# A change to a kernel

A Trainium2 kernel in raw Bass. Each change is traced through the code before it is run; then its result is given, and at the end why.

## The inputs

From the reference program:

~~~python
D_MODEL = 1024
BATCH = 1
SEQ = 2048
DEPTH = 1
CHUNK = 64
MEM_LEN = 256
D_CONV = 3 * D_MODEL // 8
CONV_K = 31
D_POOL = 3 * D_MODEL // 8
POOL_WINDOWS = (2, 4, 8, 16)
N_POOL_GROUPS = len(POOL_WINDOWS)
POOL_GROUP = D_POOL // N_POOL_GROUPS
D_MEM = D_MODEL - D_CONV - D_POOL
N_MEM_HEADS = 4
MEM_HEAD_DIM = D_MEM // N_MEM_HEADS
D_MIX = D_CONV + D_POOL + D_MEM
D_IN = 2 * D_CONV + D_POOL + D_MEM
D_FF = 11 * D_MODEL // 4
FFN_K = 3
LN_EPS = 1e-5
DEEPNORM_ALPHA = (2.0 * DEPTH) ** 0.25
DEEPNORM_BETA = (8.0 * DEPTH) ** -0.25
kernel_name = "hybrid_conv_pool_memxattn_deepnorm_encoder"
_drawn_inputs = setup_inputs
def setup_inputs(seed: int = 0) -> dict:
    key = jax.random.key(seed)
    ks = jax.random.split(key, 24)
    f32 = jnp.float32
    nrm = lambda k, shape, s: jax.random.normal(k, shape, f32) * s
    L = DEPTH
    return {
        "x": nrm(ks[0], (BATCH, SEQ, D_MODEL), 1.0),
        "mem": nrm(ks[1], (BATCH, MEM_LEN, D_MODEL), 1.0),
        "ln0_g": 1.0 + nrm(ks[2], (D_MODEL,), 0.02),
        "ln0_b": nrm(ks[3], (D_MODEL,), 0.02),
        "w_in": nrm(ks[4], (L, D_MODEL, D_IN), D_MODEL ** -0.5),
        "conv_w": nrm(ks[5], (L, CONV_K, D_CONV), CONV_K ** -0.5),
        "conv_b": nrm(ks[6], (L, D_CONV), 0.02),
        "conv_ln_g": 1.0 + nrm(ks[7], (L, D_CONV), 0.02),
        "conv_ln_b": nrm(ks[8], (L, D_CONV), 0.02),
        "pool_w": nrm(ks[9], (L, N_POOL_GROUPS, POOL_GROUP, POOL_GROUP), POOL_GROUP ** -0.5),
        "pool_scale": 1.0 + nrm(ks[10], (L, D_POOL), 0.1),
        "w_mk": nrm(ks[11], (L, D_MODEL, D_MEM), D_MODEL ** -0.5),
        "w_mv": nrm(ks[12], (L, D_MODEL, D_MEM), D_MODEL ** -0.5 * DEEPNORM_BETA),
        "w_out": nrm(ks[13], (L, D_MIX, D_MODEL), D_MIX ** -0.5 * DEEPNORM_BETA),
        "ln1_g": 1.0 + nrm(ks[14], (L, D_MODEL), 0.02),
        "ln1_b": nrm(ks[15], (L, D_MODEL), 0.02),
        "w_up": nrm(ks[16], (L, D_MODEL, 2 * D_FF), D_MODEL ** -0.5),
        "ffn_conv_w": nrm(ks[17], (L, FFN_K, 2 * D_FF), FFN_K ** -0.5),
        "ffn_conv_b": nrm(ks[18], (L, 2 * D_FF), 0.02),
        "w_down": nrm(ks[19], (L, D_FF, D_MODEL), D_FF ** -0.5 * DEEPNORM_BETA),
        "ln2_g": 1.0 + nrm(ks[20], (L, D_MODEL), 0.02),
        "ln2_b": nrm(ks[21], (L, D_MODEL), 0.02),
    }
def setup_inputs(seed=0):
    import zlib
    import numpy as np
    out = dict(_drawn_inputs(seed))
    spreads = {}
    factors = {'mem': 3.846,
     'ln0_g': 2.669,
     'ln0_b': 2.992,
     'conv_b': 7.414,
     'conv_ln_g': 40.429,
     'conv_ln_b': 44.094,
     'w_mk': 4.455,
     'w_mv': 3.731,
     'ln1_g': 2.757,
     'ln1_b': 2.748,
     'ffn_conv_b': 6.926,
     'ln2_g': 8.744,
     'ln2_b': 8.128}
    for name, (base, spread) in spreads.items():
        noise = np.random.default_rng([zlib.crc32(name.encode()), seed]).standard_normal(out[name].shape)
        drawn = base * np.exp(spread * noise) if base else spread * noise
        out[name] = __import__('jax').numpy.asarray(drawn.astype(out[name].dtype))
    for name, factor in factors.items():
        out[name] = (out[name] * factor).astype(out[name].dtype)
    return out
~~~

## The kernel

This version passes the check below. Parts that the changes do not touch are left out, as marked.

~~~python
import concourse.bass as bass
from concourse import mybir
from collections import namedtuple
from contextlib import ExitStack
F32 = mybir.dt.float32
F32R = mybir.dt.float32r
ACT = mybir.ActivationFunctionType
ALU = mybir.AluOpType
AX = mybir.AxisListType
P = 128
D = 1024
SEQ = 2048
KT = D // P
D_CONV = D_POOL = 3 * D // 8
CONV_K = 31
POOL_WINDOWS = (2, 4, 8, 16)
POOL_GROUP = D_POOL // len(POOL_WINDOWS)
HEADS = 4
D_MEM = D - D_CONV - D_POOL
HEAD_DIM = D_MEM // HEADS
MEM = 256
# ... lines 22 to 24 left out
CT = D_CONV // P
QT = D_MEM // P
# ... lines 27 to 45 left out
GROUP = 16
PHASES = 8
HALF = SEQ // 2
LAGS = 5
POOL_LAGS = (2, 2, 2, 3)
CONV_GROUPS = D_CONV // GROUP
POOL_GROUPS = D_POOL // GROUP
CONV_PAIRS = CONV_GROUPS // 2
# ... lines 54 to 59 stand in the diff
    TT = CH // P
    RING = 6
    COLS = (512, 512, 384)
    with ExitStack() as ctx:
# ... lines 64 to 80 left out
        wb = ctx.enter_context(nc.psum_tensor("wb0", [P, 6, 512], F32))
# ... lines 82 to 116 left out
        def _(sp):
# ... lines 118 to 125 left out
            def load_w(i):
                part, k0, k1, slot, dst = pieces[i]
# ... lines 128 to 131 left out
                src = a["w_in"][k0 * P:k1 * P, columns(part)].rearrange("(k p) s -> p k s", p=P)
# ... lines 133 to 142 left out
            def store_rest(c):
# ... lines 144 to 147 left out
                for t in range(QT):
                    row = D_CONV + D_POOL + t * P
                    dst = mix_d[row:row + P, :].rearrange("p (r h q) -> p r h q", r=PHASES, h=2)[:, 4 * (c % 2):4 * (c % 2) + 4, c // 2, :]
# ... lines 151 to 358 left out
def mixing_phase(nc, a, x0_d, cp_d, mix_d, x1_d, xop_d, used):
    CH = 256
    NCH = SEQ // CH
    TT = CH // P
    MT = MEM // P
    NG = CONV_GROUPS + POOL_GROUPS
    NP = PAIRS_ALL
    LEAD = max(LAGS, max(POOL_LAGS)) - 1
    QS = SEQ // PHASES
    with ExitStack() as ctx:
        sb = lambda n, s, d=F32: ctx.enter_context(nc.sbuf_tensor(n, s, d))
        sem = lambda n: ctx.enter_context(nc.semaphore(n))
        wo_hi = sb("wout_hi", [P, KT, D], F32R)
        wo_lo = sb("wout_lo", [P, KT, D], F32R)
# ... lines 373 to 378 left out
        kt_hi = sb("keysT_hi", [P, QT, 2, MEM], F32R)
        kt_lo = sb("keysT_lo", [P, QT, 2, MEM], F32R)
        v_hi = sb("values_hi", [P, MT, HEADS, P], F32R)
        v_lo = sb("values_lo", [P, MT, HEADS, P], F32R)
        mc = sb("mix_in", [P, 2, KT, CH])
        prob = sb("probs", [P, TT, HEADS * MEM])
        xr = sb("x0_in", [P, 2, D])
        r1 = sb("x1_out", [P, 2, D])
# ... lines 387 to 391 left out
        cln = sb("conv_ln", [P, 2, CT])
        psc = sb("pool_scale", [P, CT])
        late = sb("x1_operands_out", [P, 4 * D])
        cb = sb("conv_bias", [P, CONV_GROUPS])
# ... lines 396 to 399 left out
        lead_x = sb("pool_edge_x", [P, PAIRS_ALL - CONV_PAIRS, 2, 2])
# ... lines 401 to 405 left out
        ps_s = ctx.enter_context(nc.psum_tensor("scores_ps", [P, 2, 512], F32))
        ps_t = ctx.enter_context(nc.psum_tensor("probT_ps", [P, 2, 512], F32))
        ps_o = ctx.enter_context(nc.psum_tensor("attn_ps", [P, 512], F32))
        ps_m = ctx.enter_context(nc.psum_tensor("moment_ps", [P, 512], F32))
        ps_y = ctx.enter_context(nc.psum_tensor("y_ps", [P, 2, 512], F32))
        gx_in = [sem(f"group_in{i}") for i in range(4)]
        gt_in = [sem(f"taps_in{i}") for i in range(2)]
        early1_in = sem("second_q_conv_loaded")
        edge_x = sem("pool_edge_input")
# ... lines 415 to 417 left out
        gt_lo = sem("taps_lo_done")
        gt_ok = sem("conv_bands_done")
        edge_step = sem("pool_edge_step")
        g_mm = sem("group_mm_done")
        g_out = sem("group_evac")
        g_fix = sem("pool_edge_done")
        g_stored = [sem(f"group_stored{i}") for i in range(4)]
        bias_in = sem("conv_bias_loaded")
        bands = sem("pool_bands_done")
# ... lines 427 to 431 left out
        land = [sem(f"prep_loaded{i}") for i in range(4)]
        prep_hi = sem("prep_hi")
        prep_lo = sem("prep_lo")
        prep_zero = sem("prep_zero")
        prep_mm = sem("prep_mm")
        prep_ev = sem("prep_evac")
        kv_lo = sem("kv_lo_done")
        wo_land = [sem(f"wout_loaded{i}") for i in range(4)]
        wo_h = sem("wout_hi_done")
        wo_l = sem("wout_lo_done")
# ... lines 442 to 459 left out
        o_lo = sem("attn_lo_done")
# ... lines 461 to 486 left out
        wo_more = late[:, 0:2 * D].rearrange("p (a d) -> p a d", a=2)
# ... lines 488 to 492 left out
        r_wv = mc[:, 1, :, :]
        memT_hi, memT_lo = mx_hi[:, 0, :, :], mx_lo[:, 0, :, :]
        wk_hi, wk_lo = mx_hi[:, 1, :, :], mx_lo[:, 1, :, :]
# ... lines 496 to 507 stand in the diff
        GX = 2 * (LEAD + QS)
        gx_l = wide_lo[:, BAND:BAND + 3 * GX].rearrange("p (n g q) -> p n g q", n=3, g=2)
        gx_h = wo_lo[:, 6:8, :].rearrange("p k d -> p (k d)")[:, 0:3 * GX].rearrange("p (n g q) -> p n g q", n=3, g=2)
        band_h = wo_hi[:, 6:8, :].rearrange("p k d -> p (k d)")[:, 0:sum(POOL_LAGS) * P].rearrange("p (n j) -> p n j", j=P)
# ... lines 512 to 518 stand in the diff
            for ci in range(CT)}
        pool_blocks = []
        for g in range(len(POOL_WINDOWS)):
            d0 = g * POOL_GROUP
            while d0 < (g + 1) * POOL_GROUP:
# ... lines 524 to 529 stand in the diff
                sp.dma_start(mc[:, s, k0:k1, u * P:(u + 1) * P], src).then_inc(landed, 16)
        def store_x1(sp, c, u):
            sp.wait_ge(x1_ready, c * TT + u + 1)
            sp.dma_start(x1_d[bass.ds(c * CH + u * P, P), :], r1[:, u, :]).then_inc(x1_stored[u], 16)
        def store_operands(sp, c):
# ... lines 535 to 539 left out
            for j, src in slots:
                sp.dma_start(xop_d[bass.ds(first + j * NCH * P, P), :], src.rearrange("p k t -> p (k t)")).then_inc(xop_stored, 16)
# ... lines 542 to 544 left out
            sp.dma_start(xr[:, u, :], x0_d[bass.ds(c * CH + u * P, P), :]).then_inc(x_loaded[u], 16)
        @block.sync
# ... lines 547 to 573 stand in the diff
                for t, p, n, d0, g in pool_blocks:
                    c0 = g * POOL_GROUP
                    sp.dma_start(r_pw[p:p + n, t, c0:c0 + POOL_GROUP], a["pool_wT"][g, d0:d0 + n, :]).then_inc(land[3], 16)
            tap_cols = (slice(0, TAPS_FIRST), slice(TAPS_FIRST, CONV_GROUPS))
            taps_src = a["conv_taps"].rearrange("p (n j) -> p n j", j=TAP_COLS)
            sp.dma_start(taps[:, tap_cols[0], :], taps_src[:, tap_cols[0], :]).then_inc(gt_in[0], 16)
# ... lines 580 to 584 left out
            for m in range(NP):
                if m + 4 < NP:
                    load_pair(m + 4)
                if m == 0:
                    sp.dma_start(r_memT, a["memT"].rearrange("(k p) m -> p k m", p=P)).then_inc(land[0], 16)
                if m == 1:
                    sp.dma_start(r_wk, a["w_mk"].rearrange("(k p) m -> p k m", p=P)).then_inc(land[1], 16)
                if m == 2:
                    sp.dma_start(psc[:, :], a["pool_scale"]).then_inc(land[3], 16)
                    load_pool_weights()
# ... lines 595 to 630 stand in the diff
            sp.wait_ge(prep_lo, 4)
            for u in range(TT):
# ... lines 633 to 664 left out
        def _(pool):
# ... lines 666 to 692 left out
            def link(ins):
                made[0] += 1
                ins.then_inc(bands, 1)
                pool.wait_ge(bands, made[0])
            rows = "p (c r) -> p c r"
            link(pool.memset(same, 1.0))
            same_cr = same.rearrange(rows, r=PHASES)
            link(pool.affine_select(out=same_cr, in_=same_cr, compare_op=ALU.is_ge, fill=0.0, base=0,
# ... lines 701 to 706 stand in the diff
                    band = band_raw[:, n, :].rearrange(rows, r=PHASES)
                    link(pool.affine_select(out=band, in_=same_cr, compare_op=ALU.is_ge, fill=0.0, base=PHASES * s,
                                            pattern=[[PHASES, GROUP], [1, PHASES]], channel_multiplier=-1))
# ... lines 710 to 724 left out
            def edge_link(ins):
                step[0] += 1
# ... lines 727 to 739 stand in the diff
            rstds(0, None)
            with pool.Fori(1, NCH) as c:
# ... lines 742 to 744 left out
        def _(pe):
            def scores(c, u):
# ... lines 747 to 756 left out
            def mean(c):
                pe.wait_ge(c_sum, c + 1)
                pe.matmul(ps_m[:, 0:CH], ones[:, :], csum[:, 0, :], start=True, stop=True).then_inc(c_mean, 1)
            def turn(c, u):
# ... lines 761 to 772 left out
            def turn_x1(c, u):
# ... lines 774 to 781 left out
            def variance(c):
                pe.wait_ge(c_sum2, c + 1)
                pe.matmul(ps_m[:, CH:2 * CH], ones[:, :], csum[:, 1, :], start=True, stop=True).then_inc(c_var, 1)
            def attend(c):
# ... lines 786 to 797 left out
            def project(c, s, n):
# ... lines 799 to 806 left out
                for k in range(KT):
                    for i, (w, x) in enumerate(exact_parts(mx_hi[:, s, k, tok], mx_lo[:, s, k, tok], wo_hi[:, k, cols], wo_lo[:, k, cols])):
                        last = pe.matmul(ps_y[:, b, :], w, x, start=(k == 0 and i == 0), stop=(k == KT - 1 and i == 2))
# ... lines 810 to 834 stand in the diff
                        for i, x in enumerate((h, l)):
                            last = pe.matmul(bank, band_h[:, first + s, :], x[:, :, cols], start=(s == 0 and i == 0), stop=(s == lags - 1 and i == 1))
                    last.then_inc(g_mm, 2)
            def keys():
                pe.wait_ge(prep_lo, 2)
# ... lines 840 to 871 left out
            for m in range(NP):
                pair(m)
                if m == 3:
# ... lines 875 to 908 stand in the diff
                scores(c, 1)
                unit(1)
                variance(c)
                turn(c, 0)
                unit(2)
                turn(c, 1)
                unit(3)
# ... lines 916 to 922 stand in the diff
            for n in range(2 * TT):
                project(NCH - 1, 1, n)
# ... lines 925 to 931 left out
        def _(act):
            def query_hi(c, s):
                if isinstance(c, int) and c == 0:
                    act.wait_ge(land[1], 48)
                elif isinstance(c, int) and c == 1:
                    act.wait_ge(early1_in, 16 * 2 * TT)
                else:
                    act.wait_ge(mc_loaded[s], 32 * (c // 2 + 1) if isinstance(c, int) else 16 * (c - s) + 32)
                act.wait_ge(s_ready, c * TT)
                act.activation(q_hi[:, :, :], mc[:, s, 2 * CT:KT, :], ACT.Copy).then_inc(q_h, 1)
            def pooled_hi(c, s):
                if isinstance(c, int) and c < 2:
                    act.wait_ge(mc_loaded[s], 16 * TT)
                if not (isinstance(c, int) and c < 2):
                    act.wait_ge(y_ready, (c - 1) * 2 * TT)
                act.activation(mx_hi[:, s, CT:2 * CT, :], mc[:, s, CT:2 * CT, :], ACT.Copy).then_inc(p_h, 1)
            def exps(c, u):
# ... lines 949 to 955 stand in the diff
                last.then_inc(s_exp, 1)
            def squares(c, s):
                act.wait_ge(c_dev, c + 1)
                act.activation(csq[:, :, :], mc[:, s, 0:CT, :], ACT.Square).then_inc(c_sq, 1)
            def deviation(c):
                act.wait_ge(c_var, c + 1)
                act.wait_ge(c_scl, c)
                act.activation(crs[:, :], ps_m[:, CH:2 * CH], ACT.Sqrt, bias=eps[:, :]).then_inc(c_std, 1)
            def swish(c, s):
                act.wait_ge(c_scl, c + 1)
                for t in range(CT):
                    last = act.activation(csq[:, t, :], mc[:, s, t, :], ACT.Silu, bias=cln[:, 1, t:t + 1], scale=cln[:, 0, t:t + 1])
                last.then_inc(c_act, 1)
                act.wait_ge(c_act, c + 1)
                act.activation(mx_hi[:, s, 0:CT, :], csq[:, :, :], ACT.Copy).then_inc(c_hi, 1)
            def turned_hi(c, u):
                for b in range(2):
                    act.wait_ge(t_ready, 2 * (c * TT + u) + b + 1)
                    if u == 0 and b == 0:
                        act.wait_ge(o_ready, c)
                    act.activation(pt_hi[:, 4 * b:4 * b + 4, u * P:(u + 1) * P], ps_t[:, b, :].rearrange("p (k t) -> p k t", k=4), ACT.Copy).then_inc(t_hi, 1)
            def attn_hi(c, s):
                act.wait_ge(o_ready, c + 1)
                act.activation(mx_hi[:, s, 2 * CT:KT, :], ps_o[:, :].rearrange("p (t s) -> p t s", t=QT), ACT.Copy).then_inc(o_hi, 1)
            def norm(c, u):
                act.wait_ge(ln_stats, c * TT + u + 1)
# ... lines 982 to 988 stand in the diff
            def pair_hi(m):
                act.wait_ge(gx_in[m % 4], 16 * (m // 4 + 1))
                if m >= 3:
                    act.wait_ge(g_mm, 2 * m - 4)
                act.activation(gx_h[:, m % 3, :, LEAD:LEAD + QS], gx_raw[:, m % 4, :, :], ACT.Copy).then_inc(gx_hi, 1)
# ... lines 994 to 1009 stand in the diff
                    first += lags
            def keys_out():
                for t in range(QT):
# ... lines 1013 to 1037 left out
            for m in range(NP):
# ... lines 1039 to 1041 left out
                if m == 1:
                    act.wait_ge(land[0], 16)
                    act.activation(memT_hi, r_memT, ACT.Copy).then_inc(prep_hi, 1)
                if m == 2:
# ... lines 1046 to 1093 stand in the diff
                    act.wait_ge(x1t_psum, c * 4 + u * 2 + b + 1)
                    if u == 0 and not (isinstance(c, int) and c == 0):
                        act.wait_ge(xop_stored, c * (16 * 7))
                    act.activation(xt[:, u, 4 * b:4 * b + 4, :], ps_t[:, b, :].rearrange("p (k t) -> p k t", k=4), ACT.Copy).then_inc(x1t_out, 1)
            def chunk(c, s, before, before2, after=True):
# ... lines 1099 to 1109 left out
                if before is not None:
                    norm(before, 0)
                swish(c, s)
                pooled_hi(c, s)
# ... lines 1114 to 1123 stand in the diff
            chunk(NCH - 2, 0, NCH - 3, NCH - 4)
            chunk(NCH - 1, 1, NCH - 2, NCH - 3, after=False)
            norm(NCH - 2, 1)
# ... lines 1127 to 1132 left out
        def _(dve):
            made = [0]
            def link(ins):
                made[0] += 1
                ins.then_inc(chain, 1)
                dve.wait_ge(chain, made[0])
# ... lines 1139 to 1141 left out
            def query_low(c, s):
                dve.wait_ge(q_h, c + 1)
                dve.tensor_tensor(q_lo[:, :, :], mc[:, s, 2 * CT:KT, :], q_hi[:, :, :].bitcast(F32), ALU.subtract).then_inc(q_l, 1)
            def conv_total(c, s):
                if isinstance(c, int) and c == 0:
                    dve.wait_ge(land[2], 48)
                link(dve.tensor_tensor(csum[:, 0, :], mc[:, s, 0, :], mc[:, s, 1, :], ALU.add))
                dve.tensor_tensor(csum[:, 0, :], csum[:, 0, :], mc[:, s, 2, :], ALU.add).then_inc(c_sum, 1)
            def query_lo(c, s):
                query_low(c, s)
                conv_total(c, s)
            def pooled_lo(c, s):
                dve.wait_ge(p_h, c + 1)
                dve.tensor_tensor(mx_lo[:, s, CT:2 * CT, :], mc[:, s, CT:2 * CT, :], mx_hi[:, s, CT:2 * CT, :].bitcast(F32), ALU.subtract).then_inc(p_l, 1)
            def maxima(c, u):
                dve.wait_ge(s_ready, c * TT + u + 1)
                link(dve.tensor_reduce(sm[:, u, 0:HEADS], ps_s[:, :, :].rearrange("p t (h m) -> p (t h) m", m=MEM), AX.X, ALU.max))
                dve.tensor_scalar(sm[:, u, HEADS:2 * HEADS], sm[:, u, 0:HEADS], -SCALE, None, ALU.mult).then_inc(s_max, 1)
            def normalise(c, u):
# ... lines 1161 to 1166 left out
            def deviations(c, s):
                dve.wait_ge(c_mean, c + 1)
                mean = ps_m[:, 0:CH].rearrange("p (o s) -> p o s", o=1).to_broadcast((P, CT, CH))
                dve.tensor_tensor(mc[:, s, 0:CT, :], mc[:, s, 0:CT, :], mean, ALU.subtract).then_inc(c_dev, 1)
            def square_sum(c):
                dve.wait_ge(c_sq, c + 1)
                link(dve.tensor_tensor(csum[:, 1, :], csq[:, 0, :], csq[:, 1, :], ALU.add))
                dve.tensor_tensor(csum[:, 1, :], csum[:, 1, :], csq[:, 2, :], ALU.add).then_inc(c_sum2, 1)
            def scale_conv(c, s):
                dve.wait_ge(c_std, c + 1)
                link(dve.reciprocal(crs[:, :], crs[:, :]))
                rstd = crs[:, :].rearrange("p (o s) -> p o s", o=1).to_broadcast((P, CT, CH))
                dve.tensor_tensor(mc[:, s, 0:CT, :], mc[:, s, 0:CT, :], rstd, ALU.mult).then_inc(c_scl, 1)
            def conv_lo(c, s):
                dve.wait_ge(c_hi, c + 1)
                dve.tensor_tensor(mx_lo[:, s, 0:CT, :], csq[:, :, :], mx_hi[:, s, 0:CT, :].bitcast(F32), ALU.subtract).then_inc(c_lo, 1)
            def turned_lo(c, u):
                for b in range(2):
                    dve.wait_ge(t_hi, 2 * (c * TT + u) + b + 1)
                    part = (slice(None), slice(4 * b, 4 * b + 4), slice(u * P, (u + 1) * P))
                    dve.tensor_tensor(pt_lo[part], ps_t[:, b, :].rearrange("p (k t) -> p k t", k=4), pt_hi[part].bitcast(F32), ALU.subtract).then_inc(t_lo, 1)
            def attn_lo(c, s):
                dve.wait_ge(o_hi, c + 1)
                dve.tensor_tensor(mx_lo[:, s, 2 * CT:KT, :], ps_o[:, :].rearrange("p (t s) -> p t s", t=QT), mx_hi[:, s, 2 * CT:KT, :].bitcast(F32), ALU.subtract).then_inc(o_lo, 1)
            def residual(c, n):
# ... lines 1192 to 1200 left out
            def statistics(c, u):
                dve.wait_ge(y_used, 2 * (c * TT + u) + 2)
                dve.bn_stats(st[:, u, 0:6], r1[:, u, 0:512])
                link(dve.bn_stats(st[:, u, 6:12], r1[:, u, 512:1024]))
                dve.bn_aggr(st[:, u, 12:14], st[:, u, 0:12]).then_inc(ln_var, 1)
            def affine(c, u):
                dve.wait_ge(ln_norm, c * TT + u + 1)
                link(dve.tensor_tensor(r1[:, u, :], r1[:, u, :], g_b[:, 0, :], ALU.mult))
                dve.tensor_tensor(r1[:, u, :], r1[:, u, :], g_b[:, 1, :], ALU.add).then_inc(x1_ready, 1)
            def prep_low(lo, raw, hi, n):
                dve.wait_ge(prep_hi, n)
                dve.tensor_tensor(lo, raw, hi.bitcast(F32), ALU.subtract).then_inc(prep_lo, 1)
            def wout_lo(n):
                k = wo_order[n]
                dve.wait_ge(wo_h, n + 1)
                dve.tensor_tensor(wo_lo[:, k, :], wo_raw[wo_use[n]], wo_hi[:, k, :].bitcast(F32), ALU.subtract).then_inc(wo_l, 1)
# ... lines 1217 to 1231 stand in the diff
                dve.tensor_tensor(out, tap, mask, ALU.mult).then_inc(gt_ok, 1)
            def edge_ratios():
# ... lines 1234 to 1252 left out
            dve.wait_ge(bands, 3)
# ... lines 1254 to 1256 left out
            conv_band(2)
            taps_lo(1, slice(TAPS_FIRST, CONV_GROUPS))
# ... lines 1259 to 1271 stand in the diff
                    prep_low(wk_lo, r_wk, wk_hi, 2)
                if m == 4:
                    dve.wait_ge(land[3], 16 * (len(pool_blocks) + 1))
# ... lines 1275 to 1287 left out
                if m == 7:
                    dve.wait_ge(prep_ev, QT + MT)
                    for t in range(MT):
                        for h in range(2):
                            src = ps_o[:, t * D_MEM:(t + 1) * D_MEM].rearrange("p (a b d) -> p a b d", a=2, b=2)[:, :, h, :]
                            o = slice(h * HEAD_DIM, (h + 1) * HEAD_DIM)
# ... lines 1294 to 1335 stand in the diff
                maxima(c, 0)
                deviations(c, s)
# ... lines 1338 to 1357 left out
                pooled_lo(c, s)
                if before is not None:
# ... lines 1360 to 1366 stand in the diff
                chunk(h * 2, 0, h * 2 - 1, h * 2 - 2)
                chunk(h * 2 + 1, 1, h * 2, h * 2 - 1)
# ... lines 1369 to 1381 left out
PAIRS = (4, 4, 3, 4, 4)
# ... lines 1383 to 1386 left out
FIRST_PAIR = (0, 0, 0, 3, 7)
UP_STAGES = 2
# ... lines 1389 to 2009 left out
def build(nc, a, out):
    x0_d = nc.dram_tensor("x0_scratch", (SEQ, D), F32).ap()
    cp_d = nc.dram_tensor("conv_pool_in_scratch", (D_CONV + D_POOL, SEQ), F32).ap()
    mix_d = nc.dram_tensor("mix_scratch", (D, SEQ), F32).ap()
    x1_d = nc.dram_tensor("x1_scratch", (SEQ, D), F32).ap()
    xop_d = nc.dram_tensor("x1_operands", (2 * 7 * 4 * P, 512), F32).ap()
    h_d = nc.dram_tensor("hidden_scratch", (D_FF, SEQ), F32).ap()
    wdt_d = nc.dram_tensor("wdown_sums_scratch", (4 * (FFB // 2) * P, 512), F32).ap()
    part_d = nc.dram_tensor("y_scratch", (SEQ, D), F32).ap()
# ... lines 2019 to 2030 left out
        taps = np.zeros((GROUP, PHASES, CONV_GROUPS, LAGS, PHASES), w.dtype)
# ... lines 2032 to 2068 left out
~~~

## The check

Each version is built for the chip and then run in the instruction-level simulator with its race detector on. The run must end, and the outputs must be finite and agree with the reference within bounds. A version can fail by a data race, a semaphore race, a deadlock, NaN or inf, wrong values, a read of memory that it has not written, or a refusal by the build. The simulator fills memory that was never written with NaN and refuses most reads of bytes that still belong to an earlier tile.

## Change 1, to the kernel above

~~~diff
--- before.py
+++ after.py
@@ -54,6 +54,9 @@
 PAIRS_ALL = CONV_PAIRS + POOL_GROUPS // 2
 TAP_COLS = LAGS * PHASES
 TAPS_FIRST = 4
+HALF_CONV = CONV_PAIRS // 2
+ORDER = (list(range(HALF_CONV)) + [m for i in range(HALF_CONV) for m in (CONV_PAIRS + i, HALF_CONV + i)]
+         + list(range(CONV_PAIRS + HALF_CONV, PAIRS_ALL)))
 def project_phase(nc, a, x0_d, cp_d, mix_d, used):
     CH = 512
     NCH = SEQ // CH
@@ -496,12 +499,14 @@
         wv_hi, wv_lo = pt_hi[:, :, :], pt_lo[:, :, :]
         r_pw = xr[:, :, :].rearrange("p a b -> p (a b)")[:, 0:CT * D_POOL].rearrange("p (t c) -> p t c", t=CT)
         wo_order = list(range(CT, 2 * CT)) + list(range(CT)) + list(range(2 * CT, KT))
-        wo_raw = [r1[:, 0, :], r1[:, 1, :], wo_more[:, 0, :], wo_more[:, 1, :]]
-        wo_use = [0, 1, 0, 1, 2, 3, 0, 1]
+        flat_mc = [mc[:, i, 0:4, :].rearrange("p k s -> p (k s)") for i in range(2)]
+        wo_raw = flat_mc + [wo_more[:, 0, :], wo_more[:, 1, :], r1[:, 0, :], r1[:, 1, :]]
+        wo_use = [0, 1, 0, 4, 5, 2, 3, 4]
+        wo_sem = [i % 4 for i in wo_use]
         gx_raw = late[:, 0:2048].rearrange("p (n g q) -> p n g q", n=4, g=2)
         g_res = late[:, 2048:4096].rearrange("p (n g q) -> p n g q", n=4, g=2)
-        taps = r1[:, 0, 0:CONV_GROUPS * TAP_COLS].rearrange("p (n j) -> p n j", j=TAP_COLS)
-        tap_parts = prob[:, :, :].rearrange("p u m -> p (u m)")[:, 0:2 * CONV_GROUPS * TAP_COLS].rearrange("p (n e j) -> p n e j", e=2, j=TAP_COLS)
+        taps = prob[:, 0, 0:CONV_GROUPS * TAP_COLS].rearrange("p (n j) -> p n j", j=TAP_COLS)
+        tap_parts = r1[:, :, :].rearrange("p u m -> p (u m)")[:, 0:2 * CONV_GROUPS * TAP_COLS].rearrange("p (n e j) -> p n e j", e=2, j=TAP_COLS)
         wide_hi, wide_lo = (x[:, 0:3, :].rearrange("p k d -> p (k d)") for x in (wo_hi, wo_lo))
         BAND = 2 * LAGS * P
         gt = [wide_hi[:, 0:BAND], wide_hi[:, BAND:2 * BAND], wide_lo[:, 0:BAND]]
@@ -512,7 +517,8 @@
         band_raw = g_b[:, :, :].rearrange("p n d -> p (n d)")[:, 0:sum(POOL_LAGS) * P].rearrange("p (n j) -> p n j", j=P)
         same = g_b[:, :, :].rearrange("p n d -> p (n d)")[:, sum(POOL_LAGS) * P:(sum(POOL_LAGS) + 1) * P]
         g_bank = [ps_y[:, 0, :], ps_y[:, 1, :], ps_m[:, :]]
-        fold_bank = [ps_s[:, 0, :], ps_s[:, 1, :], ps_o[:, :]]
+        fold_bank = [ps_t[:, 0, :], ps_t[:, 1, :], ps_o[:, :]]
+        last_conv = ORDER.index(CONV_PAIRS - 1)
         fold_pairs = {ci: [di for di in range(CT) if any(
             g * POOL_GROUP < (ci + 1) * P and (g + 1) * POOL_GROUP > ci * P and
             g * POOL_GROUP < (di + 1) * P and (g + 1) * POOL_GROUP > di * P for g in range(len(POOL_WINDOWS)))]
@@ -524,6 +530,14 @@
                 n = min((g + 1) * POOL_GROUP - d0, P - d0 % P)
                 pool_blocks.append((d0 // P, d0 % P, n, d0 - g * POOL_GROUP, g))
                 d0 += n
+        def is_conv(m):
+            return ORDER[m] < CONV_PAIRS
+        def pool_no(m):
+            return ORDER[m] - CONV_PAIRS
+        def groups_done(n):
+            return 2 * ORDER.index(n // 2) + n % 2 + 1
+        def bank_of(m):
+            return (ps_y[:, 0, :], ps_y[:, 1, :], ps_m[:, :])[m % 3 if m <= last_conv else m % 2]
         def load_chunk(sp, c, s, k0, k1, landed):
             for u in range(TT):
                 src = mix_d[k0 * P:k1 * P, :].rearrange("(k p) (r h q) -> p k r h q", p=P, r=PHASES, h=2)[:, :, TT * (c % 4) + u, c // 4, :]
@@ -547,27 +561,30 @@
         def _(sp):
             def load_wo(n):
                 slot = wo_use[n]
-                earlier = wo_use[:n].count(slot)
-                if slot >= 2:
+                if slot in (2, 3):
                     sp.wait_ge(gx_lo, NP)
                     sp.wait_ge(edge_x, NP - CONV_PAIRS)
-                if earlier:
-                    sp.wait_ge(wo_l, max(i for i in range(n) if wo_use[i] == slot) + 1)
+                if slot in (4, 5):
+                    sp.wait_ge(gt_ok, CONV_GROUPS)
+                if wo_sem[:n].count(wo_sem[n]):
+                    sp.wait_ge(wo_l, max(i for i in range(n) if wo_sem[i] == wo_sem[n]) + 1)
                 k = wo_order[n]
-                sp.dma_start(wo_raw[slot], a["w_out"][k * P:(k + 1) * P, :]).then_inc(wo_land[slot], 16)
+                sp.dma_start(wo_raw[slot], a["w_out"][k * P:(k + 1) * P, :]).then_inc(wo_land[wo_sem[n]], 16)
             def load_pair(m):
                 if m >= 4:
                     sp.wait_ge(gx_lo, m - 3)
-                if m >= 4 + CONV_PAIRS:
-                    sp.wait_ge(edge_x, m - 3 - CONV_PAIRS)
-                src = cp_d[m * 2 * GROUP:(m + 1) * 2 * GROUP, :].rearrange("(g c) (r q) -> (c r) g q", g=2, r=PHASES)
+                    if not is_conv(m - 4):
+                        sp.wait_ge(edge_x, pool_no(m - 4) + 1)
+                row = ORDER[m] * 2 * GROUP
+                src = cp_d[row:row + 2 * GROUP, :].rearrange("(g c) (r q) -> (c r) g q", g=2, r=PHASES)
                 sp.dma_start(gx_raw[:, m % 4, :, :], src).then_inc(gx_in[m % 4], 16)
             def store_pair(m):
-                if m < CONV_PAIRS:
+                if is_conv(m):
                     sp.wait_ge(g_out, 2 * m + 2)
                 else:
-                    sp.wait_ge(g_fix, m - CONV_PAIRS + 1)
-                dst = mix_d[m * 2 * GROUP:(m + 1) * 2 * GROUP, :].rearrange("(g c) (r q) -> (c r) g q", g=2, r=PHASES)
+                    sp.wait_ge(g_fix, pool_no(m) + 1)
+                row = ORDER[m] * 2 * GROUP
+                dst = mix_d[row:row + 2 * GROUP, :].rearrange("(g c) (r q) -> (c r) g q", g=2, r=PHASES)
                 sp.dma_start(dst, g_res[:, m % 4, :, :]).then_inc(g_stored[m % 4], 16)
             def load_pool_weights():
                 sp.wait_ge(prep_zero, 4)
@@ -595,36 +612,37 @@
                 if m == 3:
                     sp.wait_ge(prep_lo, 2)
                     sp.dma_start(r_wv, a["w_mv"].rearrange("(k p) m -> p k m", p=P)).then_inc(land[2], 16)
-                if m in (4, 5):
-                    sp.wait_ge(gt_lo, 2)
-                    load_wo(m - 4)
+                if m == 4:
+                    sp.wait_ge(prep_lo, 1)
+                    load_wo(0)
+                    load_chunk(sp, 0, 0, 2 * CT, KT, land[1])
+                if m == 5:
+                    sp.dma_start(cln[:, 0, :], a["conv_ln_g"]).then_inc(land[0], 16)
+                    sp.dma_start(cln[:, 1, :], a["conv_ln_b"]).then_inc(land[0], 16)
                 if m == 6:
-                    load_chunk(sp, 0, 0, 2 * CT, KT, land[1])
+                    sp.wait_ge(prep_lo, 3)
+                    load_wo(1)
+                    load_chunk(sp, 1, 1, 2 * CT, KT, early1_in)
                 if m == 7:
                     load_wo(2)
-                if m == 9:
-                    load_wo(3)
                 if m:
                     store_pair(m - 1)
-                if m == 13:
+                if m == last_conv + 1:
                     for i, s in enumerate(g_stored):
-                        sp.wait_ge(s, 16 * (CONV_PAIRS // 4 + (i == 0)))
+                        sp.wait_ge(s, 16 * len(range(i, last_conv + 1, 4)))
+                    sp.wait_ge(wo_l, CT)
                     load_chunk(sp, 0, 0, 0, CT, land[2])
-                if m == 14:
-                    sp.wait_ge(prep_lo, 3)
-                    load_chunk(sp, 1, 1, 2 * CT, KT, early1_in)
                     load_chunk(sp, 1, 1, 0, CT, early1_in)
-                if m == 16:
-                    sp.dma_start(cln[:, 0, :], a["conv_ln_g"]).then_inc(land[0], 16)
-                    sp.dma_start(cln[:, 1, :], a["conv_ln_b"]).then_inc(land[0], 16)
+                if m == last_conv + 2:
+                    load_wo(3)
+                    load_wo(4)
             store_pair(NP - 1)
-            for n in range(4, 6):
-                load_wo(n)
+            load_wo(5)
+            load_wo(6)
             for s in g_stored:
                 sp.wait_ge(s, 16 * NP // 4)
             load_chunk(sp, 0, 0, CT, 2 * CT, mc_loaded[0])
             load_chunk(sp, 1, 1, CT, 2 * CT, mc_loaded[1])
-            load_wo(6)
             load_wo(7)
             sp.wait_ge(bands_hi, len(POOL_WINDOWS))
             sp.wait_ge(gt_ok, CONV_GROUPS)
@@ -701,6 +719,8 @@
                                     pattern=[[-PHASES, GROUP], [0, PHASES]], channel_multiplier=1))
             link(pool.affine_select(out=same_cr, in_=same_cr, compare_op=ALU.is_ge, fill=0.0, base=PHASES - 1,
                                     pattern=[[PHASES, GROUP], [0, PHASES]], channel_multiplier=-1))
+            for x in (kt_hi, kt_lo, v_hi, v_lo):
+                link(pool.memset(x[:, :, :, :].bitcast(mybir.dt.uint32), 0))
             n = 0
             for w, lags in zip(POOL_WINDOWS, POOL_LAGS):
                 for s in range(lags):
@@ -727,13 +747,13 @@
                 ins.then_inc(edge_step, 1)
                 pool.wait_ge(edge_step, step[0])
             pool.wait_ge(ratio_ok, 1)
-            for m in range(CONV_PAIRS, NP):
-                i = (m - CONV_PAIRS) * 2 * GROUP // POOL_GROUP
-                x, y = lead_x[:, m - CONV_PAIRS, :, :], g_res[:, m % 4, :, 0:2]
+            for j in range(NP - CONV_PAIRS):
+                m, i = ORDER.index(CONV_PAIRS + j), j * 2 * GROUP // POOL_GROUP
+                x, y = lead_x[:, j, :, :], g_res[:, m % 4, :, 0:2]
                 factor = ratio[:, 2 * i:2 * i + 2].rearrange("p (o t) -> p o t", o=1).to_broadcast((P, 2, 2))
                 pool.wait_ge(g_out, 2 * m + 2)
-                if m > CONV_PAIRS:
-                    pool.wait_ge(g_fix, m - CONV_PAIRS)
+                if j:
+                    pool.wait_ge(g_fix, j)
                 edge_link(pool.tensor_tensor(edge[:, :, :], y, x, ALU.add))
                 edge_link(pool.tensor_tensor(edge[:, :, :], edge[:, :, :], factor, ALU.mult))
                 pool.tensor_tensor(y, edge[:, :, :], x, ALU.subtract).then_inc(g_fix, 1)
@@ -810,25 +830,25 @@
                 last.then_inc(y_ready, 1)
             def pair(m):
                 pe.wait_ge(gx_lo, m + 1)
-                if m >= CONV_PAIRS:
+                if m > last_conv:
                     pe.wait_ge(g_out, 2 * m - 2)
                 elif m >= 3:
                     pe.wait_ge(g_out, 2 * m - 4)
                 h, l = gx_h[:, m % 3, :, :], gx_l[:, m % 3, :, :]
-                if m < CONV_PAIRS:
+                if is_conv(m):
                     for g in range(2):
-                        n = 2 * m + g
+                        n = 2 * ORDER[m] + g
                         pe.wait_ge(gt_ok, n + 1)
-                        bank, tap = g_bank[m % 3][:, g * QS:(g + 1) * QS], gt[n % 3].rearrange("p (e s j) -> p e s j", e=2, j=P)
+                        bank, tap = bank_of(m)[:, g * QS:(g + 1) * QS], gt[n % 3].rearrange("p (e s j) -> p e s j", e=2, j=P)
                         for s in range(LAGS):
                             cols = slice(LEAD - s, LEAD - s + QS)
                             for i, (w, x) in enumerate(exact_parts(tap[:, 0, s, :], tap[:, 1, s, :], h[:, g, cols], l[:, g, cols])):
                                 last = pe.matmul(bank, w, x, start=(s == 0 and i == 0), stop=(s == LAGS - 1 and i == 2))
                         last.then_inc(g_mm, 1)
                 else:
-                    win = (m - CONV_PAIRS) * 2 * GROUP // POOL_GROUP
+                    win = pool_no(m) * 2 * GROUP // POOL_GROUP
                     pe.wait_ge(bands_hi, win + 1)
-                    bank = ps_y[:, m % 2, :].rearrange("p (g q) -> p g q", g=2)
+                    bank = bank_of(m).rearrange("p (g q) -> p g q", g=2)
                     lags, first = POOL_LAGS[win], sum(POOL_LAGS[:win])
                     for s in range(lags):
                         cols = slice(LEAD - s, LEAD - s + QS)
@@ -875,34 +895,42 @@
                     keys()
                 if m == 6:
                     values()
+                if m == 8:
+                    pe.wait_ge(kv_lo, 2 * QT)
+                    scores(0, 0)
                 if m == 9:
                     fold(0)
+                if m == 10:
+                    scores(0, 1)
                 if m == 11:
                     fold(1)
                 if m == 13:
                     pe.wait_ge(fold_lo, 2 * CT)
-                    scores(0, 0)
+                    turn(0, 0)
                 if m == 15:
-                    scores(0, 1)
+                    turn(0, 1)
                 if m == 16:
-                    turn(0, 0)
+                    scores(1, 0)
                 if m == 17:
+                    attend(0)
+                if m == 18:
+                    scores(1, 1)
+                if m == 19:
+                    turn(1, 0)
+                if m == 21:
+                    turn(1, 1)
+                if m == 23:
                     mean(0)
-                if m == 18:
-                    turn(0, 1)
-                if m == 20:
-                    attend(0)
+                    pe.wait_ge(o_lo, 1)
+                    attend(1)
                     variance(0)
             pe.wait_ge(g_out, NG)
-            pe.wait_ge(o_lo, 1)
             def chunk(c, s, before):
                 def unit(n):
                     if before is not None:
                         project(before, 1 - s, n)
                 scores(c, 0)
                 mean(c)
-                if isinstance(c, int) and c == 1:
-                    pe.wait_ge(wo_l, KT)
                 unit(0)
                 if not (isinstance(c, int) and c < 2):
                     turn_x1(c - 2, 1)
@@ -916,7 +944,14 @@
                 attend(c)
                 if before is not None:
                     turn_x1(before, 0)
-            chunk(1, 1, 0)
+            mean(1)
+            pe.wait_ge(wo_l, KT)
+            project(0, 0, 0)
+            project(0, 0, 1)
+            variance(1)
+            project(0, 0, 2)
+            project(0, 0, 3)
+            turn_x1(0, 0)
             with pe.Fori(1, NCH // 2) as h:
                 chunk(h * 2, 0, h * 2 - 1)
                 chunk(h * 2 + 1, 1, h * 2)
@@ -949,7 +984,7 @@
                 act.wait_ge(s_max, c * TT + u + 1)
                 act.wait_ge(t_ready, 2 * TT * c)
                 if isinstance(c, int) and c == 0:
-                    act.wait_ge(gt_ok, CONV_GROUPS)
+                    act.wait_ge(gt_lo, 2)
                 for h in range(HEADS):
                     last = act.activation(prob[:, u, h * MEM:(h + 1) * MEM], ps_s[:, h // 2, (h % 2) * MEM:(h % 2 + 1) * MEM], ACT.Exp,
                                           bias=sm[:, u, HEADS + h:HEADS + h + 1], scale=SCALE, accum_out=sm[:, u, 2 * HEADS + h:2 * HEADS + h + 1])
@@ -982,7 +1017,7 @@
                 act.activation(r1[:, u, :], r1[:, u, :], ACT.Identity, bias=st[:, u, 15:16], scale=st[:, u, 14:15]).then_inc(ln_norm, 1)
             def wout_hi(n):
                 k, slot = wo_order[n], wo_use[n]
-                act.wait_ge(wo_land[slot], 16 * (wo_use[:n].count(slot) + 1))
+                act.wait_ge(wo_land[wo_sem[n]], 16 * (wo_sem[:n].count(wo_sem[n]) + 1))
                 if n >= CT:
                     act.wait_ge(g_mm, NG)
                 act.activation(wo_hi[:, k, :], wo_raw[slot], ACT.Copy).then_inc(wo_h, 1)
@@ -994,16 +1029,16 @@
             def pair_out(m):
                 if m >= 4:
                     act.wait_ge(g_stored[m % 4], 16 * (m // 4))
-                if m < CONV_PAIRS:
+                if is_conv(m):
                     act.wait_ge(g_mm, 2 * m + 2)
                     for g in range(2):
-                        n = 2 * m + g
-                        act.activation(g_res[:, m % 4, g, :], g_bank[m % 3][:, g * QS:(g + 1) * QS], ACT.Identity, bias=cb[:, n:n + 1]).then_inc(g_out, 1)
+                        n = 2 * ORDER[m] + g
+                        act.activation(g_res[:, m % 4, g, :], bank_of(m)[:, g * QS:(g + 1) * QS], ACT.Identity, bias=cb[:, n:n + 1]).then_inc(g_out, 1)
                 else:
                     act.wait_ge(g_mm, 2 * m + 2)
-                    act.activation(g_res[:, m % 4, :, :], ps_y[:, m % 2, :].rearrange("p (g q) -> p g q", g=2), ACT.Copy).then_inc(g_out, 2)
+                    act.activation(g_res[:, m % 4, :, :], bank_of(m).rearrange("p (g q) -> p g q", g=2), ACT.Copy).then_inc(g_out, 2)
             def bands_out():
-                act.wait_ge(bands, 3 + 2 * sum(POOL_LAGS) + len(POOL_LAGS))
+                act.wait_ge(bands, 7 + 2 * sum(POOL_LAGS) + len(POOL_LAGS))
                 first = 0
                 for w, lags in zip(POOL_WINDOWS, POOL_LAGS):
                     act.activation(band_h[:, first:first + lags, :], band_raw[:, first:first + lags, :], ACT.Copy, scale=1.0 / w).then_inc(bands_hi, 1)
@@ -1046,48 +1081,56 @@
                     act.wait_ge(land[1], 16)
                     act.activation(wk_hi, r_wk, ACT.Copy).then_inc(prep_hi, 1)
                 if m == 4:
-                    act.wait_ge(prep_zero, 8)
+                    act.wait_ge(bands, 7)
                     keys_out()
                 if m == 5:
                     act.wait_ge(land[2], 16)
                     act.activation(wv_hi, r_wv, ACT.Copy).then_inc(prep_hi, 1)
+                    bands_out()
                 if m == 6:
-                    act.wait_ge(prep_zero, 9)
+                    act.wait_ge(prep_zero, 5)
                     act.activation(pw_hi[:, :, :], r_pw, ACT.Copy).then_inc(prep_hi, 1)
                     wout_hi(0)
                 if m == 7:
                     values_out()
+                    query_hi(0, 0)
+                if m == 8:
                     wout_hi(1)
-                if m == 8:
                     wout_hi(2)
-                    bands_out()
                 if m == 9:
-                    query_hi(0, 0)
+                    exps(0, 0)
                 if m == 10:
                     fold_out(0)
+                if m == 11:
+                    exps(0, 1)
                 if m == 12:
                     fold_out(1)
+                if m == 13:
+                    query_hi(1, 1)
                 if m == 14:
-                    exps(0, 0)
+                    turned_hi(0, 0)
                 if m == 16:
-                    exps(0, 1)
+                    turned_hi(0, 1)
                 if m == 17:
-                    turned_hi(0, 0)
+                    exps(1, 0)
+                if m == 18:
+                    attn_hi(0, 0)
                 if m == 19:
-                    turned_hi(0, 1)
-                    squares(0, 0)
-                if m == 21:
-                    attn_hi(0, 0)
-                    deviation(0)
+                    exps(1, 1)
+                if m == 20:
+                    turned_hi(1, 0)
                 if m == 22:
-                    act.wait_ge(land[0], 48)
-                    swish(0, 0)
+                    turned_hi(1, 1)
+            squares(0, 0)
             wout_hi(3)
-            query_hi(1, 1)
             wout_hi(4)
+            attn_hi(1, 1)
+            deviation(0)
             wout_hi(5)
+            act.wait_ge(land[0], 48)
+            swish(0, 0)
+            wout_hi(6)
             pooled_hi(0, 0)
-            wout_hi(6)
             wout_hi(7)
             def turned_x1(c, u):
                 for b in range(2):
@@ -1114,10 +1157,14 @@
                 turned_hi(c, 1)
                 attn_hi(c, s)
                 if before is not None:
-                    if isinstance(before, int) and before == 0:
-                        act.wait_ge(wo_l, KT)
                     turned_x1(before, 0)
-            chunk(1, 1, 0, None)
+            squares(1, 1)
+            query_hi(2, 0)
+            deviation(1)
+            norm(0, 0)
+            swish(1, 1)
+            pooled_hi(1, 1)
+            turned_x1(0, 0)
             with act.Fori(1, NCH // 2 - 1) as h:
                 chunk(h * 2, 0, h * 2 - 1, h * 2 - 2)
                 chunk(h * 2 + 1, 1, h * 2, h * 2 - 1)
@@ -1217,15 +1264,15 @@
             def pair_lo(m):
                 dve.wait_ge(gx_hi, m + 1)
                 cols = slice(LEAD, LEAD + QS)
-                if m >= CONV_PAIRS:
-                    dve.tensor_copy(lead_x[:, m - CONV_PAIRS, :, :], gx_raw[:, m % 4, :, 0:2]).then_inc(edge_x, 1)
+                if not is_conv(m):
+                    dve.tensor_copy(lead_x[:, pool_no(m), :, :], gx_raw[:, m % 4, :, 0:2]).then_inc(edge_x, 1)
                 dve.tensor_tensor(gx_l[:, m % 3, :, cols], gx_raw[:, m % 4, :, :], gx_h[:, m % 3, :, cols].bitcast(F32), ALU.subtract).then_inc(gx_lo, 1)
             def conv_band(n):
                 if n >= CONV_GROUPS:
                     return
                 dve.wait_ge(gt_lo, 1 + (n >= TAPS_FIRST))
                 if n >= 3:
-                    dve.wait_ge(g_mm, n - 2)
+                    dve.wait_ge(g_mm, groups_done(n - 3))
                 out = gt[n % 3].rearrange("p (e c r) -> p e c r", c=GROUP, r=PHASES)
                 tap = tap_parts[:, n, :, :].rearrange("p e (s o r) -> p (e s) o r", o=1, r=PHASES).to_broadcast((P, 2 * LAGS, GROUP, PHASES))
                 mask = same.rearrange("p (o c r) -> p o c r", o=1, r=PHASES).to_broadcast((P, 2 * LAGS, GROUP, PHASES))
@@ -1259,13 +1306,11 @@
             pair_lo(1)
             pair_lo(2)
             for m in range(NP):
-                conv_band(2 * m + 3)
-                conv_band(2 * m + 4)
+                if is_conv(m):
+                    conv_band(2 * ORDER[m] + 3)
+                    conv_band(2 * ORDER[m] + 4)
                 if m + 3 < NP:
                     pair_lo(m + 3)
-                if m == 0:
-                    for x in (kt_hi, kt_lo, v_hi, v_lo):
-                        dve.memset(x[:, :, :, :].bitcast(mybir.dt.uint32), 0).then_inc(prep_zero, 1)
                 if m == 1:
                     prep_low(memT_lo, r_memT, memT_hi, 1)
                 if m == 2:
@@ -1294,42 +1339,51 @@
                             dst = v_lo[:, t, :, :].rearrange("p (a b) d -> p a b d", b=2)[:, :, h, o]
                             hi = v_hi[:, t, :, :].rearrange("p (a b) d -> p a b d", b=2)[:, :, h, o]
                             dve.tensor_tensor(dst, src, hi.bitcast(F32), ALU.subtract).then_inc(kv_lo, 1)
+                    query_low(0, 0)
+                if m == 8:
                     wout_lo(1)
-                if m == 8:
                     wout_lo(2)
+                    edge_ratios()
                 if m == 9:
-                    query_low(0, 0)
+                    maxima(0, 0)
                 if m == 10:
+                    normalise(0, 0)
                     fold_low(0)
-                    edge_ratios()
+                if m == 11:
+                    maxima(0, 1)
                 if m == 12:
+                    normalise(0, 1)
                     fold_low(1)
+                if m == 13:
+                    query_low(1, 1)
                 if m == 14:
-                    maxima(0, 0)
-                if m == 15:
-                    normalise(0, 0)
+                    turned_lo(0, 0)
                 if m == 16:
-                    maxima(0, 1)
+                    turned_lo(0, 1)
                 if m == 17:
-                    normalise(0, 1)
-                    turned_lo(0, 0)
-                    conv_total(0, 0)
+                    maxima(1, 0)
                 if m == 18:
-                    deviations(0, 0)
+                    normalise(1, 0)
+                    attn_lo(0, 0)
                 if m == 19:
-                    turned_lo(0, 1)
-                    square_sum(0)
-                if m == 21:
-                    attn_lo(0, 0)
-                    scale_conv(0, 0)
+                    maxima(1, 1)
+                if m == 20:
+                    normalise(1, 1)
+                    turned_lo(1, 0)
                 if m == 22:
-                    conv_lo(0, 0)
+                    turned_lo(1, 1)
+            conv_total(0, 0)
+            deviations(0, 0)
+            square_sum(0)
             wout_lo(3)
-            query_lo(1, 1)
             wout_lo(4)
+            attn_lo(1, 1)
+            scale_conv(0, 0)
             wout_lo(5)
+            conv_total(1, 1)
+            conv_lo(0, 0)
+            wout_lo(6)
             pooled_lo(0, 0)
-            wout_lo(6)
             wout_lo(7)
             dve.wait_ge(consts, 32)
             def chunk(c, s, before, before2, after=True):
@@ -1360,7 +1414,19 @@
                     residual(before, 3)
                     statistics(before, 1)
                 attn_lo(c, s)
-            chunk(1, 1, 0, None)
+            deviations(1, 1)
+            residual(0, 0)
+            square_sum(1)
+            query_lo(2, 0)
+            residual(0, 1)
+            statistics(0, 0)
+            scale_conv(1, 1)
+            affine(0, 0)
+            residual(0, 2)
+            conv_lo(1, 1)
+            pooled_lo(1, 1)
+            residual(0, 3)
+            statistics(0, 1)
             dve.wait_ge(chain, made[0])
             reset()
             with dve.Fori(1, NCH // 2 - 1) as h:
~~~

### Trace

1. The diff in order.
   - Constants: `HALF_CONV` and `ORDER`, a new sequence for the 24 pairs.
   - Aliases: `wo_raw` gets six slots (`flat_mc`, `late`, `r1`), with `wo_use` and `wo_sem`. `taps` moves to `prob`, `tap_parts` to `r1`, and `fold_bank` to `ps_t`/`ps_o`.
   - Helpers: `is_conv`, `pool_no`, `groups_done`, `bank_of`.
   - SP: `load_wo`, `load_pair`, `store_pair`, and a new schedule of loads (`land`, `early1_in`).
   - Pool: four memsets of the key/value tensors counted on `bands`, and an edge loop indexed through `ORDER`.
   - PE: `pair`, the schedule inside the pair loop, and an opened-out chunk 1.
   - ACT: `exps` wait, `wout_hi`, `pair_out`, `bands_out`, schedule, chunk 1.
   - DVE: `pair_lo`, `conv_band`, memsets removed, schedule, chunk 1.

2. `ORDER` by hand. `CONV_GROUPS` is 384/16 = 24, so `CONV_PAIRS` = 12, `PAIRS_ALL` = 24 and `HALF_CONV` = 6. Positions 0 to 5 hold 0 to 5; 6 to 17 hold 12, 6, 13, 7, 14, 8, 15, 9, 16, 10, 17, 11; 18 to 23 hold 18 to 23. `last_conv` is 17.

3. Can `bank_of` reuse a bank too early? For m from 3 to 17 the bank is m % 3 and PE waits `g_out` >= 2m - 4, so pair m - 3 is evacuated. At m = 18 the bank is `ps_y[:, 0]`, last used by pair 15, and the wait is 34 (pairs 0 to 16). At m = 19 it is `ps_y[:, 1]`, last used by pair 16, wait 36. The waits cover both.

4. Can `conv_band` overwrite a live band? Band 3 at m = 0 waits `groups_done(0)` = 1. Band 23 at m = 15 (`ORDER[15]` = 10) waits `groups_done(20)` = 2*15 + 1 = 31, which is group 0 of the pair at position 15. That pair needs bands 20 and 21, made at earlier trips. Order holds and there is no cycle here.

5. Staging of pairs. `pair_hi` waits `g_mm` >= 2m - 4, so slot m % 3 is free. `load_pair(m)` waits `gx_lo` >= m - 3 and, for a pool pair four back, `edge_x` >= `pool_no(m - 4) + 1`. For m = 10, position 6 is pool pair 0 and the wait is 1. The copy into `lead_x` also precedes `gx_lo` on DVE.

6. `taps` in `prob` against `exps(0, 0)` at m = 9: the wait `act.wait_ge(gt_lo, 2)` follows both low-tap steps, the final readers of raw taps in the printed lines. `tap_parts` in `r1` needs 2*24*40 = 1920 of 2048 words, and slots 4 and 5 wait `gt_ok` >= 24 before the load overwrites them. Both aliases close.

7. Pool memsets come after the first three `bands` links, so `dve.wait_ge(bands, 3)` still means the mask is ready; `keys_out` waits 7 and `bands_out` 7 more than its band count minus the old 3, that is +4. Four `prep_zero` increments are removed and the ACT wait drops from 9 to 5, which agrees. The remaining zeroing lines are left out.

8. `wout` slots. `wo_sem` is [0, 1, 0, 0, 1, 2, 3, 0]. `wout_hi(2)` waits `wo_land[0]` >= 32, met by loads 0 and 2; load 2 is issued at SP m = 7 after `wo_l` >= 1. Load 3 waits `wo_l` >= 3. One DMA is in flight per semaphore, as the Trainium skill's page on DMA advises when it warns that two DMAs in flight sharing a semaphore can satisfy a partial count.

9. Now the moved `query_hi(1, 1)`, placed by ACT at `if m == 13`. The body is not changed by the diff: for c == 1 it runs `act.wait_ge(early1_in, 16 * 2 * TT)`. `TT` in this phase is 256/128 = 2, so the wait is for 64. Question: is 64 reachable by ACT's trip 13?

10. Who increments `early1_in`? `load_chunk` loops `for u in range(TT)` with one `dma_start(...).then_inc(landed, 16)`, so one call adds 32. The two calls are `load_chunk(sp, 1, 1, 2 * CT, KT, early1_in)` at SP m = 6, and `load_chunk(sp, 1, 1, 0, CT, early1_in)` inside `if m == last_conv + 1`, which is m = 18. After trip 6 the count stands at 32. The count for chunk 0 confirms the size: `land[1]` wants 48, one 16 for `w_mk` plus 32 for one call.

11. Can SP reach its m = 18 while ACT sits at its trip 13? Within earlier trips SP runs `store_pair(m - 1)`, and at m = 18 `store_pair(17)` comes before the block. That waits `g_out` >= 36, raised only by ACT's `pair_out`. The waits before the load also demand `g_stored[i]` for every position up to 17: position 17 is slot 1, `len(range(1, 18, 4))` = 5, so 80. These stores need `pair_out(17)`.

12. Could ACT have issued `pair_out(17)` before trip 13? The calls in the ACT loop head are left out, but the printed waits decide it. `pair_out(17)` waits `g_mm` >= 36, so PE must have finished pair 17, which waits `gx_lo` >= 18, and DVE's `pair_lo(17)` waits `gx_hi` >= 18. Moreover PE, after pair 13, calls `turn(0, 0)` and after pair 17 `attend(0)`; the matching ACT work `turned_hi(0, 0)` stands at m = 14. For position 17 `pair_hi(17)` also needs `g_mm` >= 30. DVE at its own m = 13 runs `query_low(1, 1)`, waiting `q_h` >= 2, which is the increment of the blocked instruction; its `pair_lo(17)` belongs to m = 14, after that. So pair 17 cannot run.

13. The cycle is therefore closed whatever the ACT loop head contains: ACT `query_hi(1, 1)` waits for SP's second load; SP waits for pair 17's output; pair 17 waits for `gx_lo` 18 from DVE; DVE is held at `query_low(1, 1)` behind `q_h` 2 from that same ACT instruction. The old placement after the loop avoided it because all loads had been issued by then.

14. Remaining places. `scores(0, 0)` at m = 8 writes `ps_s`, which fold no longer uses; `turn(0, 0)` at m = 13 writes `ps_t` behind `fold_lo` >= 6. `maxima(0, 0)` at DVE m = 9 waits `s_ready` from PE m = 8, and ACT's exps follow. Nothing printed fails before trip 13.

15. Weighing: the printed staging, bank and alias waits hold, while the wait of 64 on `early1_in` meets only 32 on every schedule. The forecast is that the run comes to a standstill around pair 13, with no fault seen ahead of it.

Verdict before the run: it deadlocks (chance of passing: 3 in 100).

### Result

The version deadlocked.

~~~text
DeadlockException: Deadlock detected!
simulate(): machine quiescent with 25 timeline(s) still parked — deadlock:
  core 0 I-2228: parked on SemWait { wait: SyncWait { sync_type: semaphore, id: 157, ant_name: Some("pool_edge_done"), wait_mode: sem_ge_imm, wait_value: Some(5), wait_reg: None }, receive_overhead_ns: 0 }
  core 0 I-2625: parked on SemWait { wait: SyncWait { sync_type: semaphore, id: 156, ant_name: Some("group_evac"), wait_mode: sem_ge_imm, wait_value: Some(30), wait_reg: None }, receive_overhead_ns: 8 }
  core 0 I-3330: parked on SemWait { wait: SyncWait { sync_type: semaphore, id: 202, ant_name: Some("probT_lo_done"), wait_mode: sem_ge_imm, wait_value: Some(1), wait_reg: None }, receive_overhead_ns: 29 }
  core 0 I-4394: parked on SemWait { wait: SyncWait { sync_type: semaphore, id: 147, ant_name: Some("second_q_conv_loaded"), wait_mode: sem_ge_imm, wait_value: Some(64), wait_reg: None }, receive_overhead_ns: 4 }
[cut]
~~~

## Trying a fix

Steps 9 to 13 name this fault: `second_q_conv_loaded` parked at 64 is ACT's early `query_hi(1, 1)`, with 32 reachable. The waits for `group_evac` 30, `pool_edge_done` 5 and `probT_lo_done` 1 follow. The repair splits the wait: 32 for the query, 64 before `conv_total(1, 1)`. The message is cut.

~~~diff
--- before.py
+++ after.py
@@ -970,5 +970,5 @@
                     act.wait_ge(land[1], 48)
                 elif isinstance(c, int) and c == 1:
-                    act.wait_ge(early1_in, 16 * 2 * TT)
+                    act.wait_ge(early1_in, 16 * TT)
                 else:
                     act.wait_ge(mc_loaded[s], 32 * (c // 2 + 1) if isinstance(c, int) else 16 * (c - s) + 32)
@@ -1193,4 +1193,6 @@
                 if isinstance(c, int) and c == 0:
                     dve.wait_ge(land[2], 48)
+                elif isinstance(c, int) and c == 1:
+                    dve.wait_ge(early1_in, 16 * 2 * TT)
                 link(dve.tensor_tensor(csum[:, 0, :], mc[:, s, 0, :], mc[:, s, 1, :], ALU.add))
                 dve.tensor_tensor(csum[:, 0, :], csum[:, 0, :], mc[:, s, 2, :], ALU.add).then_inc(c_sum, 1)
~~~

The first call's 32 covers the rows that `query_hi(1, 1)` reads. The second load is issued only after pair 17 is stored, hence after that ACT wait, so its increments should not race. DVE waits for 64 before reading the convolution rows, after SP can have issued both loads. The remaining risk is a fault that the standstill hid in the new schedule after pair 13 or in the opened-out chunk 1, parts of which rest on left-out waits. Chance of passing: 82 in 100.

The patched version passed the check.

The run confirms that the split wait removes the standstill and that no second fault shows in the simulator; the patched version was not run on a chip. The patch cures the fault and keeps the early query. It gives up nothing of the change. No run tested the DVE wait alone, so its need rests on the code. Moving only the call `query_hi(1, 1)` back behind ACT's pair loop would not mend it. DVE's `query_low(1, 1)` at its trip 13 would still wait for `q_h` of 2 and hold back `pair_lo(17)`, which ACT's own loop needs for pair 17. The later steps of chunk 1 that rest on the query would have to move too.

## Why change 1 failed

The rule, from the code: a wait cannot need an increment issued only after its own engine goes on. The starting kernel had the same wait of 64. There `query_hi(1, 1)` stood after the pair loop, and SP issued both loads at m = 14. A chip would hang too: the Trainium skill's page on debugging hangs lists unsatisfiable semaphore waits as a cause (not run).

The trace in hindsight. Steps 9 to 13 decided it, and they hold. Step 12 admits that the ACT loop head is left out and argues from printed waits, which suffice. SP in fact parks at `store_pair(14)`, three trips before the block the trace followed, and PE likely at `turn(0, 1)`; both stops follow from the same blocked ACT instruction. The failing run settles that nothing stops the run earlier. Steps 6 and 7 touch left-out lines (the low-tap steps, the remaining zeroing); the patched version ran past the standstill, and no fault showed there.

To carry over. When an instruction is moved earlier into a loop, recount each semaphore it waits on at the new trip, and check that no increment the wait needs depends on work that the moved instruction's own engine still owes.
